# A change to a kernel

A Trainium2 kernel in raw Bass. Each change is traced through the code before it is run; then its result is given, and at the end why.

## The inputs

From the reference program:

~~~python
D_MODEL = 1024
BATCH = 1
SEQ = 256
DEPTH = 2
GRID_W = 64
CTX_LEN = 256
N_GROUPS = 4
GROUP_W = D_MODEL // N_GROUPS
HEADS = 4
HEAD_DIM = GROUP_W // HEADS
CHUNK = 128
DIFF_QK = HEAD_DIM // 2
ROT_HALF = DIFF_QK // 2
ROPE_THETA = 10000.0
Q_BLOCK = 128
D_FF = 2816
EPS = 1e-6
G_AU, G_AV, G_BX, G_BB, G_BC, G_CF, G_DQ, G_DK, G_DV = range(9)
IN_COLS = 9 * GROUP_W
KV_COL0 = G_DK * GROUP_W
DEPTH_2 = 1
MLSTM_HEADS = 4
MLSTM_DH = 128
MLSTM_W = MLSTM_HEADS * MLSTM_DH
MLSTM_GATES = 2 * 2 * MLSTM_HEADS
MLSTM_CHUNK = 128
ATTN_Q_HEADS = 8
ATTN_KV_HEADS = 2
ATTN_GROUP = ATTN_Q_HEADS // ATTN_KV_HEADS
ATTN_DH = 64
ATTN_Q_W = ATTN_Q_HEADS * ATTN_DH
ATTN_KV_W = ATTN_KV_HEADS * ATTN_DH
WINDOW = 128
ATTN_BLOCK = 128
ROPE_BASE = 10000.0
ROPE_AXIS_FREQS = ATTN_DH // 4
N_BRANCH = 2
IN_SIZES = (MLSTM_W, MLSTM_W, MLSTM_W, MLSTM_W, MLSTM_GATES,
            ATTN_Q_W, ATTN_KV_W, ATTN_KV_W, N_BRANCH * D_MODEL)
PEER_HEADS = 8
PEER_N_KEYS = 128
PEER_KEY_DIM = 256
def setup_inputs(seed=0):
    out = dict(first_inputs(seed))
    for name, value in second_inputs(seed + 1).items():
        if name != "x":
            out[name + "_2"] = value
    return out
def setup_inputs(seed=0):
    import zlib
    import numpy as np
    out = dict(_drawn_inputs(seed))
    spreads = {}
    factors = {'norm2_g': 2.895,
     'gmlp_bs': 5.136,
     'lambda_q1': 3.424,
     'lambda_q2': 4.065,
     'lambda_k2': 3.422,
     'subln_g': 4.718,
     'norm_mix_g_2': 2.935,
     'mlstm_norm_g_2': 17.555,
     'attn_q_norm_g_2': 8.0,
     'attn_k_norm_g_2': 8.0,
     'attn_sink_2': 8.0,
     'norm_ffn_g_2': 11.848}
    for name, (base, spread) in spreads.items():
        noise = np.random.default_rng([zlib.crc32(name.encode()), seed]).standard_normal(out[name].shape)
        drawn = base * np.exp(spread * noise) if base else spread * noise
        out[name] = __import__('jax').numpy.asarray(drawn.astype(out[name].dtype))
    for name, factor in factors.items():
        out[name] = (out[name] * factor).astype(out[name].dtype)
    return out
~~~

## The kernel

This version passes the check below. Parts that the changes do not touch are left out, as marked.

~~~python
import math
from contextlib import ExitStack
import numpy as np
import concourse.bass as bass
from concourse import mybir
F32 = mybir.dt.float32
F32R = mybir.dt.float32r
U32 = mybir.dt.uint32
ALU = mybir.AluOpType
ACT = mybir.ActivationFunctionType
AX_X = mybir.AxisListType.X
DEPTH = 2
EPS = 1e-6
NRAW = 4
# ... lines 15 to 24 left out
    def mark(self, *key):
        self.n += 1
        if key:
            self.values[key] = self.n
        return self.sem, 1
# ... lines 30 to 32 left out
    def then_inc(self, sem, n):
        return self
# ... lines 35 to 39 left out
    def wait_ge(self, signal, *key):
        if self.e is None:
            return
        n = signal.values[key]
        if self.passed.get(signal.name, 0) < n:
            self.passed[signal.name] = n
            self.e.wait_ge(signal.sem, n)
    def wait_sem(self, name, sem, n):
        if self.e is None:
            return
        if self.passed.get(name, 0) < n:
            self.passed[name] = n
            self.e.wait_ge(sem, n)
class Tensor(Engine):
    def mm(self, out, lhs, rhs, first, last, skip=False):
# ... lines 55 to 64 stand in the diff
        self.mm(out, ll, rh, False, False, skip)
        return self.mm(out, lh, rh, False, last, skip)
    def turn(self, out, src, eye):
        if self.e is None:
            return DRY
        return self.e.transpose(out, src, eye)
class Vector(Engine):
    def tt(self, out, a, b, op):
        return DRY if self.e is None else self.e.tensor_tensor(out, a, b, op)
    def ts(self, out, a, s0, s1, op0, op1=None):
        if self.e is None:
# ... lines 76 to 83 left out
    def copy(self, out, a):
        return DRY if self.e is None else self.e.tensor_copy(out, a)
# ... lines 86 to 89 left out
    def memset(self, out, v):
        return DRY if self.e is None else self.e.memset(out, v)
# ... lines 92 to 102 left out
    def copy(self, out, a, **kw):
        return DRY if self.e is None else self.e.activation(out, a, ACT.Copy, **kw)
class Ring:
    def __init__(self, at, names, until):
        self.at, self.n, self.names, self.until = list(at), 0, names, until
    def take(self, key, *release):
        i = self.at[self.n % len(self.at)]
        self.n += 1
        self.names[key] = i
        before = self.until.get(i)
        self.until[i] = release
        return i, before
def _fields(spec):
    at, out = 0, {}
    for name, n in spec:
        out[name] = (at, n)
# ... lines 119 to 125 stand in the diff
CST, NCST = _fields([("perm1", 128), ("cos1", 256), ("sin1", 256), ("dftn", 1024), ("cd", 128), ("sd", 128),
                     ("ws", 1024), ("bs", 512)])
CS2, NCS2 = _fields([("perm2", 128), ("cos2", 256), ("sin2", 256), ("cf", 512), ("cb", 512), ("win", 256),
                     ("sel", 512)])
class Box:
    pass
def weight_tiles(ins):
# ... lines 133 to 145 stand in the diff
            for what in fills_at(l, u):
                if what[0] == "four":
# ... lines 148 to 155 stand in the diff
            for m in range(8 * third, min(8 * third + 8, 22)):
                add(("wup", l, m), ins[f"wup{l}"][m])
                add(("wup", l, 22 + m), ins[f"wup{l}"][22 + m])
                if m == 0:
                    ada(l, 40, 48)
            n = 128 * min(8, 22 - 8 * third)
            for m in range(8):
                add(("wdn", l, third, m), ins[f"wdn{l}"][8 * third + m, :, 0:n], n)
                if third < 2:
                    ada(l + 1, 8 * third + m, 8 * third + m + 1)
    w2 = ins["win2"]
    ada(2, 16, 17)
    for i in (16, 17):
        add(("w2", i), w2[i], pool=2)
# ... lines 170 to 180 stand in the diff
        add(("wbr", m), ins["wbr2"][m])
    for m in range(8):
        add(("wout", 2, m), ins["wout2"][m])
    ada(2, 40, 41)
    for m in range(2):
        add(("wq", m), ins["wq2"][m])
    ada(2, 41, 48)
    for m in range(2, 16):
        add(("wq", m), ins["wq2"][m])
    for m in range(2):
        add(("keys", m), ins["keys2"][m], TILE, False)
    for m in range(128):
        add(("up", m), ins["ut2"][m], pool=1 if m >= 2 else False)
    for m in range(128):
        add(("down", m), ins["v2"][m])
# ... lines 196 to 213 left out
def ada_at(l, u):
    n = n_units(l)
    return 17 + 20 * u // n, 17 + 20 * (u + 1) // n
# ... lines 217 to 222 left out
def build(nc, ins, out):
    with ExitStack() as ctx:
        emit(nc, ctx, ins, out)
def emit(nc, ctx, ins, out):
    def sb(name, n, dt=F32, at=ctx):
        return at.enter_context(nc.sbuf_tensor(name, [128, n], dt))
    RAW = sb("RAW", NRAW * TILE)
    TH = sb("TH", NSPLIT * TILE, F32R)
    TL = sb("TL", NSPLIT * TILE, F32R)
    HXh = sb("HXh", 2048, F32R)
    HXl = sb("HXl", 2048, F32R)
    XX = sb("XX", 2048)
    PT = sb("P", NPAR)
# ... lines 236 to 242 stand in the diff
    HTl = sb("Hl", 4096, F32R, at=early)
    CT = sb("C", NCST, at=early)
    X = XT[:, :].rearrange("p (k t) -> p k t", k=8)
# ... lines 246 to 252 stand in the diff
    RT = [SQ[2][:, 0:256], SQ[2][:, 256:512]]
    layers = []
    for l in range(DEPTH):
        y, phase, temps = Box(), ExitStack(), ExitStack()
        y.MIX = sb(f"l{l}MIX", 4096, at=phase)[:, :].rearrange("p (k t) -> p k t", k=8)
        y.prob = [sb(f"l{l}prob{i}", 1024, at=temps) for i in range(2)]
        y.att = [sb(f"l{l}att{i}", 512, at=temps) for i in range(2)]
        y.attT = [sb(f"l{l}attT{i}", 512, at=temps) for i in range(2)]
        y.q, y.k, y.u, y.cv, y.o = (sb(f"l{l}{n}", 1024, at=temps)[:, :].rearrange("p (j t) -> p j t", j=2)
                                    for n in ("q", "k", "u", "cv", "o"))
        y.vd, y.va = (sb(f"l{l}{n}", 1024, at=temps)[:, :].rearrange("p (b c) -> p b c", b=4) for n in ("vd", "va"))
# ... lines 264 to 269 left out
        first = [t[:, :].rearrange("p (k t) -> p k t", k=4) for t in (HXh, HXl)]
        y.MIXh, y.MIXl = ([z[k // 4][:, k % 4, :] for k in range(8)] for z in zip(first, second))
# ... lines 272 to 304 left out
    early.close()
# ... lines 306 to 316 left out
    e.S = [upper(2048) for _ in range(2)]
# ... lines 318 to 329 left out
    PS = [ctx.enter_context(nc.psum_tensor(f"ps{i}", [128, 512], F32)) for i in range(8)]
    ADA_BANK = PS[7]
# ... lines 332 to 335 left out
    s_ring = [sem(f"ring_in{i}") for i in range(NRAW)]
    sems = {n: sem(n) for n in ("pe_done", "dve_done", "act_done", "pool_done")}
    values = {n: {} for n in sems}
    def par(name, a=0, b=None):
        at, n = PAR[name]
        return PT[:, at + a:at + (n if b is None else b)]
    def cst(name, a=0, b=None):
        at, n = (CST if name in CST else CS2)[name]
        return CT[:, at + a:at + (n if b is None else b)]
    eye, ones, iota = par("eye"), par("ones"), par("iota")
    order = weight_tiles(ins)
    at_tile = {t[0]: i for i, t in enumerate(order)}
    assert len(at_tile) == len(order)
    slot_of, user_of, before = {}, [None] * NSPLIT, {}
# ... lines 350 to 354 left out
    def raw(i):
        return RAW[:, (i % NRAW) * TILE:(i % NRAW) * TILE + order[i][2]]
# ... lines 357 to 360 left out
    def weights(i, n=128):
        return [v.rearrange("p (k m) -> p k m", m=n) for v in (high(i), low(i))]
    def adac(l, part, k, s):
# ... lines 364 to 368 left out
    def tensor_program(pe, s):
        P, D, A, G = s
        bank_until.clear()
        ring = [Ring(range(7), bank_of, bank_until)]
        squares = [0]
        def bank(key, *release):
            i, freed = ring[0].take(key, *release)
            if freed:
                pe.wait_ge(*freed)
            return PS[i]
        def fence(k):
# ... lines 380 to 409 stand in the diff
                pe.wait_ge(A, "square", squares[0])
                pe.mm(o[:, 0:t], lhs, SQ[square_in(tag, i)][:, 0:t], i == 0, i == n - 1)\
                    .then_inc(*P.mark("squared", squares[0]))
                squares[0] += 1
        def project(key, rhs, t, ready, *release):
            i = at_tile[key]
            split_done(i)
            o = bank(("z",) + key, *release)
            wh, wl = weights(i)
            for k in range(8):
                pe.wait_ge(*ready(k))
                last = pe.mm3(o[:, 0:t], (wh[:, k, :], wl[:, k, :]), rhs(k), k == 0, k == 7)
            last.then_inc(*P.mark("used", i))
        def project_two(keys, rhs, t, ready, *releases):
            two = [at_tile[key] for key in keys]
            o = []
            for i, key, release in zip(two, keys, releases):
                split_done(i)
                o.append(bank(("z",) + key, *release))
            for k in range(8):
                pe.wait_ge(*ready(k))
                for z, i in enumerate(two):
                    wh, wl = weights(i)
                    last = pe.mm3(o[z][:, 0:t], (wh[:, k, :], wl[:, k, :]), rhs(k), k == 0, k == 7)
# ... lines 434 to 437 left out
        def turn_rows(i, n, key, *release):
            pe.wait_ge(A, "tr", *key)
            o = bank(("row",) + key, *release)
            for tb in range(n):
                c = slice(128 * tb, 128 * tb + 128)
                last = pe.turn(o[:, c], TR[i][:, c], eye)
            last.then_inc(*P.mark("row", *key))
        ada(0, 0, 2)
        stats(("n1", 0), 8, 512, ones)
        ada(0, 2, 16)
        for l, y in enumerate(layers):
# ... lines 449 to 453 left out
            pe.mm(o[:, 0:2], ones[0:32, :], nlam_lp[0:32, :], True, True).then_inc(*P.mark("lam", l))
            if l:
                stats(("n1", l), 8, 512, ones)
# ... lines 457 to 466 left out
            def rope(name, j):
# ... lines 468 to 470 left out
                pe.mm(o[:, 0:256], cst("perm1"), src[:, j, 0:256], True, True).then_inc(*P.mark("rp", l, name, j))
# ... lines 472 to 483 left out
            def scores(n):
# ... lines 485 to 488 left out
                for mp in range(2):
                    o = bank(("s", l, n, mp), A, "exp", l, n, mp)
                    r = r0 + 32 * mp
                    last = pe.mm_at(o[:, 0:cols], y.q[r:r + 32, j, 256 * st + 128 * qb:256 * st + 128 * qb + 128],
                                    y.k[r:r + 32, j, k0:k0 + cols], (r, 0))
                last.then_inc(*P.mark("s", l, n))
            def fill(what):
                if what[0] == "mix_a":
# ... lines 497 to 499 left out
                    for tb in range(NTB):
                        for hh in range(2):
                            hd = 2 * j + hh
                            last = pe.mm(o[64 * hh:64 * hh + 64, 128 * tb:128 * tb + 128],
# ... lines 504 to 511 left out
                elif what[0] == "four2":
# ... lines 513 to 515 left out
                    for c in range(2):
                        last = pe.mm(o[:, :], y.fc[:, 2 * st + c, 128 * j:128 * j + 128],
# ... lines 518 to 521 left out
                    pe.mm(o[:, 0:256], cst("cd"), y.PQ[j][:, 0:256], True, False)
                    pe.mm(o[:, 0:256], cst("sd"), y.PQ[j][:, 256:512], False, True)\
# ... lines 524 to 530 left out
            for n, (st, qb, hd) in enumerate(units):
# ... lines 532 to 534 left out
                for c in range(nk):
                    last = pe.turn(o[:, 128 * c:128 * c + 128], y.att[n % 2][:, 128 * c:128 * c + 128], eye)
# ... lines 537 to 541 left out
                ada(l, *ada_at(l, n))
# ... lines 543 to 546 left out
                for c in range(nk):
                    tb = c + (0 if st == 0 else 2)
                    last = pe.mm(o[r0:r0 + 64, 0:128], y.vd[:, tb, 64 * hd:64 * hd + 64],
                                 y.attT[n % 2][:, 128 * c:128 * c + 128], c == 0, c == nk - 1)
                last.then_inc(*P.mark("o", l, n))
            for j in range(2):
                ada(l, 37 + j, 38 + j)
                stats(("o", l, j), 1, T, par("blk64"))
# ... lines 555 to 564 left out
            stats(("n2", l), 8, T, ones)
# ... lines 566 to 568 left out
            for third in range(3):
# ... lines 570 to 578 left out
                for i in range(8):
                    key = ("wdn", l, third, i)
                    w = at_tile[key]
                    split_done(w)
                    o = bank(("z",) + key, D, "res2", l, third, i)
                    wh, wl = weights(w)
                    for k, mm_ in enumerate(ms):
                        pe.wait_ge(D, "mid_low", l, mm_)
                        last = pe.mm3(o[:, 0:T], (wh[:, k, :], wl[:, k, :]),
# ... lines 588 to 592 left out
        stats(("final",), 8, 256, ones)
# ... lines 594 to 596 left out
        stats(("n1", 2), 8, 512, ones)
# ... lines 598 to 602 left out
        split_done(w)
        wh, wl = weights(w, 16)
        for g in range(4):
            o = bank(("gate_row", g), D, "gate_row", g, 1)
            for k in range(8):
                c = slice(4 * g, 4 * g + 4)
                pe.wait_ge(*h1(k))
                last = pe.mm3(o[0:4, :], (wh[:, k, c], wl[:, k, c]), (Hh[:, k, :], Hl[:, k, :]), k == 0, k == 7)
            last.then_inc(*P.mark("gate_row", g))
        P.note("used", w)
        def head_stats(c):
            stats(("head", c), 1, 512 if c == 4 else 256, par("blk64"))
        def head_rope(c):
# ... lines 616 to 618 left out
            pe.mm(o[:, 0:256], cst("perm2"), src, True, True).then_inc(*P.mark("hr", c))
# ... lines 620 to 636 left out
        def scores2(n):
# ... lines 638 to 641 left out
            pe.mm_at(o[:, :], m.qa[r:r + 64, c, 128 * qb:128 * qb + 128], m.ka[r:r + 64, :], (r, 0))\
                .then_inc(*P.mark("s2", n))
        def recur5(d):
            pe.wait_ge(D, "rec_cols", d)
            o = bank(("rec", d), D, "rec_t", d)
            for tb in range(4):
                last = pe.turn(o[:, 4 * tb:4 * tb + 4], m.spare[4 * d + 3][:, 128 * tb:128 * tb + 128], eye[0:4, 0:4])
# ... lines 649 to 664 left out
        for n, (c, kv, qb) in enumerate(a_units):
            pe.wait_ge(D, "att2", n)
            o = bank(("turn2", n), A, "attT2", n)
            for kc in range(4):
                last = pe.turn(o[:, 128 * kc:128 * kc + 128], m.prob[n % 3][:, 128 * kc:128 * kc + 128], eye)
# ... lines 670 to 681 left out
            for kc in range(4):
                last = pe.mm(o[r:r + 64, 0:128], m.vt[:, kc, 64 * kv:64 * kv + 64],
# ... lines 684 to 687 left out
        def lstm_scores(hd):
# ... lines 689 to 691 left out
            for tb in range(4):
                if tb % 2 == 0:
                    o = bank(("ls", hd, tb // 2), D, "weighed", hd, 1)
                last = pe.mm(o[:, 256 * (tb % 2):256 * (tb % 2) + 256], m.km[:, hd, 128 * tb:128 * tb + 128],
# ... lines 696 to 698 left out
        def row(hd, d):
# ... lines 700 to 702 left out
            pe.mm(o[:, :], cst("sel", 128 * hd, 128 * hd + 128)[0:4, :], m.keep[d][0:4, :], True, True)\
# ... lines 704 to 706 left out
        for hd in range(4):
            for d in range(2):
# ... lines 709 to 717 left out
                for which, c0 in (("num", 0), ("den", 256)):
                    for i, tb in enumerate((2, 3, 0, 1)):
                        lo, hi, _ = seen(d, tb)
                        lhs = m.vm[:, tb, 128 * hd:128 * hd + 128] if which == "num" else ones
                        last = pe.mm(o[:, c0 + lo:c0 + hi], lhs, m.PP[d][:, 256 * tb + lo:256 * tb + hi],
# ... lines 723 to 726 left out
        for z in range(2):
            stats(("lstm", z), 1, 512, ones)
        fence("merge")
        for mm_ in range(8):
# ... lines 731 to 734 left out
            split_done(w)
            wh, wl = weights(w)
            o = bank(("z", "wbr", mm_), D, "merged_a", mm_)
            for k in range(8):
                pe.wait_ge(D, "branch_low", k)
                last = pe.mm3(o[:, 256 * (k // 4):256 * (k // 4) + 256], (wh[:, k, :], wl[:, k, :]),
# ... lines 741 to 744 left out
                    lambda k: (D, "merge_low", k), D, "res1", 2, i)
        def hx(k):
            return e.HX[0][:, k, :], e.HX[1][:, k, :]
        def h3(k):
            return G, "h_low", "m2", 2, k
        stats(("n2", 2), 8, 256, ones)
        ada(2, 40, 41)
        project_two([("wq", 0), ("wq", 1)], hx, 256, h3, (A, "pq", 0), (A, "pq", 1))
        fence("experts")
        ada(2, 41, 48)
        for c in range(2, 16):
# ... lines 756 to 762 stand in the diff
                    o = bank(("ks", tb, q4), A, "ks", tb, q4)
                    for z in range(4):
                        c = 4 * q4 + z
                        last = pe.mm(o[:, 128 * z:128 * z + 128], e.q[:, c, 128 * tb:128 * tb + 128],
                                     raw(w)[:, 128 * (c % 8):128 * (c % 8) + 128], True, True)
                    last.then_inc(*P.mark("ks", tb, q4))
            P.note("used", w)
        u_ring, rest = Ring(range(3), bank_of, bank_until), Ring(range(3, 7), bank_of, bank_until)
        def up(lo, hi):
            ring[0] = u_ring
            for a in range(lo, hi):
                project(("up", a), hx, 256, h3, A, "gelu", a)
            ring[0] = rest
        def turn_choice(tb):
            pe.wait_ge(D, "chosen", tb)
            o = bank(("choice", tb), D, "choice", tb, 2)
            for z, v in enumerate((e.idA, e.idB, e.gsm)):
                last = pe.turn(o[:, 128 * z:128 * z + 128], v, eye)
# ... lines 781 to 788 left out
        for q in range(64):
# ... lines 790 to 794 left out
            for yy in range(4):
                c = slice(128 * yy, 128 * yy + 128)
                last = pe.mm(o[:, c], ob[:, c], oa[:, c], True, True)
# ... lines 798 to 801 left out
        for a in range(128):
            w = at_tile["down", a]
            split_done(w)
# ... lines 805 to 811 left out
        for tb in range(2):
            for half in range(2):
                o = bank(("turn_out", tb, half), A, "out", tb, half)
                pe.wait_ge(D, "added", 7)
                for z in range(4):
                    last = pe.turn(o[:, 128 * z:128 * z + 128], e.XP[:, 4 * half + z, 128 * tb:128 * tb + 128], eye)
# ... lines 818 to 826 left out
    def scalar_program(act, s):
        P, D, A, G = s
# ... lines 829 to 837 left out
        def highs(upto):
            while done[0] <= min(upto, len(order) - 1):
                i = done[0]
                done[0] += 1
                if not order[i][3]:
                    continue
                act.wait_sem(f"ring_in{i % NRAW}", s_ring[i % NRAW], 16 * (i // NRAW + 1))
                if before[i] is not None:
                    act.wait_ge(P, "used", before[i])
                act.copy(high(i), raw(i)).then_inc(*A.mark("high", i))
        def ada(b, lo, hi):
            for i in range(lo, hi):
                if i == 0:
# ... lines 851 to 866 stand in the diff
            for i, src in enumerate(srcs):
                j, n = square_in(tag, i), squares[0]
                if j in square_user:
                    act.wait_ge(P, "squared", square_user[j])
                act.act(SQ[j][:, 0:t], src, ACT.Square).then_inc(*A.mark("square", n))
                square_user[j] = n
                squares[0] += 1
            act.wait_ge(P, "squared", squares[0] - 1)
            if divided[0]:
                act.wait_ge(D, "rstd", *divided[0])
            divided[0] = tag
            act.act(STD[:, 0:t], ps("ss", *tag)[:, 0:t], ACT.Sqrt, bias=epsc, scale=1.0 / div)\
# ... lines 879 to 894 left out
        for l, y in enumerate(layers):
# ... lines 896 to 964 left out
            for n, (st, qb, hd) in enumerate(units):
# ... lines 966 to 974 left out
                ada(l, *ada_at(l, n))
# ... lines 976 to 989 left out
            for third in range(3):
                ms = range(8 * third, min(8 * third + 8, 22))
                for mm_ in ms:
# ... lines 993 to 1001 left out
                    act.copy(o, ps("z", "wup", l, mm_)[:, 0:T], scale=par(f"fconv{l}", 3 * mm_ + 1, 3 * mm_ + 2))\
# ... lines 1003 to 1048 left out
        def exps2(n):
# ... lines 1050 to 1058 left out
            act.act(es, par("sink", hd, hd + 1), ACT.Exp, bias=mx).then_inc(*A.mark("sink2", n))
# ... lines 1060 to 1106 left out
        for hd in range(4):
            for d in range(2):
                for tb in range(4):
                    n = 8 * hd + 4 * d + tb
                    lo, hi, _ = seen(d, tb)
                    dd = m.DD[n % 3]
                    act.wait_ge(D, "decay", n)
                    act.act(dd[:, lo:hi], dd[:, lo:hi], ACT.Exp).then_inc(*A.mark("decay", n))
# ... lines 1115 to 1160 left out
        def up(lo, hi):
            for a in range(lo, hi):
# ... lines 1163 to 1173 left out
        for q in range(64):
# ... lines 1175 to 1177 left out
            for yy in range(3):
                tk = 4 * q + yy
                last = act.act(oa[:, 128 * yy:128 * yy + 128], iota, ACT.Abs, scale=-1.0, bias=e.iA[:, tk:tk + 1])
                last.then_inc(*A.mark("apart", q, yy))
            act.wait_ge(A, "apart", q, 2)
            act.act(oa[:, 0:384], oa[:, 0:384], ACT.Relu, scale=-1.0, bias=ones[:, 0:1]).then_inc(*A.mark("hot_a", q))
# ... lines 1184 to 1197 left out
    def vector_program(dve, s):
        P, D, A, G = s
# ... lines 1200 to 1202 left out
            D.note("fence", k)
            for other in (P, A, G):
                dve.wait_ge(other, "fence", k)
        def used(*key):
            return "used", at_tile[key]
        def lows(upto):
            while done[0] <= min(upto, len(order) - 1):
                i = done[0]
                done[0] += 1
                if order[i][3] and not order[i][4]:
                    dve.wait_ge(A, "high", i)
# ... lines 1214 to 1224 stand in the diff
                    dve.wait_ge(P, "adac", b, g)
                    dve.tt(ADAS[b % 2][:, 8 * g:8 * g + 8].rearrange("p (m c) -> p m c", c=2),
                           ps("adac", b, g)[:, 0:8].rearrange("p (m c) -> p m c", c=2),
                           bias.rearrange("p (m o) -> p m o", o=1).to_broadcast([128, 4, 2]), ALU.add)\
                        .then_inc(*D.mark("ada", b, g))
        def scales(tag, l, name, part, slot):
            o = MOD[:, 16 * slot:16 * slot + 16].rearrange("p (m c) -> p m c", c=2)
            src = ADAS[l % 2][:, 16 * part:16 * part + 16].rearrange("p (m c) -> p m c", c=2)
            dve.wait_ge(D, "ada", l, 2 * part + 1)
            dve.ts(o, src, 1.0, None, ALU.add).then_inc(*D.mark("scale1", *tag))
            dve.wait_ge(D, "scale1", *tag)
            dve.tt(o, o, par(name).rearrange("p (m o) -> p m o", o=1).to_broadcast([128, 8, 2]), ALU.mult)\
                .then_inc(*D.mark("scale", *tag))
        def stats(tag, t):
# ... lines 1239 to 1241 left out
            dve.recip(RSTD[:, 0:t], STD[:, 0:t]).then_inc(*D.mark("rstd", *tag))
        def modulated(tag, l, slot, shift, t, streams):
# ... lines 1244 to 1247 left out
            for k in range(8):
# ... lines 1249 to 1251 left out
                dve.tt(v, X[:, k, 0:t], RSTD[:, 0:t], ALU.mult).then_inc(*D.mark("h_norm", *tag, k))
                dve.wait_ge(D, "h_norm", *tag, k)
                for st in streams:
                    vs = v[:, 256 * st:256 * st + 256]
                    dve.ts(vs, vs, MOD[:, 16 * slot + 2 * k + st:16 * slot + 2 * k + st + 1], adac(l, shift, k, st),
                           ALU.mult, ALU.add).then_inc(*D.mark("h_mod", *tag, k, st))
        def residual(key, o, l, row, gate, streams):
            for st in streams:
                x = X[:, row, 256 * st:256 * st + 256]
                last = dve.stt(x, o[:, 256 * st:256 * st + 256], adac(l, gate, row, st), x, ALU.mult, ALU.add)
                last.then_inc(*D.mark(*(key if st == streams[-1] else ())))
        def conv_taps(key, o, src, w, n):
            ov, sv = o.rearrange("p (s t) -> p s t", t=256), src.rearrange("p (s t) -> p s t", t=256)
            dve.stt(ov[:, :, 1:256], sv[:, :, 0:255], w(0), ov[:, :, 1:256], ALU.mult, ALU.add)\
                .then_inc(*D.mark(*key, "before"))
            dve.wait_ge(D, *key, "before")
# ... lines 1268 to 1273 stand in the diff
        ada(0, 2, 16)
        dve.wait_sem("x_in", s_x, 16)
        for l, y in enumerate(layers):
            lam_init = 0.8 - 0.6 * math.exp(-0.3 * l)
            strs, units = streams_of(l), units_of(l)
            T = 256 * len(strs)
            NTB = T // 128
            scales(("m1", l), l, f"n1g{l}", 1, 0)
            lm = par(f"lam{l}")
            dve.tt(nlam_lp[0:32, :], lm[0:32, 0:2], lm[0:32, 2:4], ALU.mult).then_inc(*D.mark("lp", l))
            dve.wait_ge(A, "le", l)
            dve.tt(nlam, nlam_le[:, 1:2], nlam_le[:, 0:1], ALU.subtract).then_inc(*D.mark("nlam0", l))
            dve.wait_ge(D, "nlam0", l)
            dve.ts(nlam, nlam, -lam_init, None, ALU.add).then_inc(*D.mark("nlam", l))
            dve.ts(sg, par(f"subln{l}"), 1.0 - lam_init, None, ALU.mult).then_inc(*D.mark("sg", l))
# ... lines 1289 to 1362 left out
            def fill(what):
# ... lines 1364 to 1383 left out
                elif what[0] == "gate":
# ... lines 1385 to 1391 left out
                    if g == 4:
                        bx, o = y.bx[:, j, 0:T], y.cv[:, j, 0:T]
                        def tap(i):
                            return par(f"sconv{l}", 3 * j + i, 3 * j + i + 1)
# ... lines 1396 to 1407 left out
            for n in range(len(units)):
# ... lines 1409 to 1414 left out
                ada(l, *ada_at(l, n))
# ... lines 1416 to 1418 left out
            for j in range(2):
# ... lines 1420 to 1422 left out
                dve.stt(y.MIX[:, 6 + j, 0:T], y.o[:, j, 0:T], sg, RSTD[:, 0:T], ALU.mult, ALU.mult)\
# ... lines 1424 to 1429 left out
            for k in range(8):
                dve.wait_ge(A, "mix_high", l, k)
                dve.tt(y.MIXl[k][:, 0:T], y.MIX[:, k, 0:T], y.MIXh[k][:, 0:T].bitcast(F32), ALU.subtract)\
# ... lines 1433 to 1443 left out
            for third in range(3):
                ms = range(8 * third, min(8 * third + 8, 22))
                for mm_ in ms:
# ... lines 1447 to 1451 left out
                    def tap(i):
                        return par(f"fconv{l}", 3 * mm_ + i, 3 * mm_ + i + 1)
# ... lines 1454 to 1462 left out
                    dve.tt(y.MIDl[:, mm_ % 8, 0:T], o, y.MIDh[:, mm_ % 8, 0:T].bitcast(F32), ALU.subtract)\
# ... lines 1464 to 1474 left out
        for k in range(8):
            dve.stt(X[:, k, 0:256], X[:, k, 0:256], par("finalg", k, k + 1), RSTD[:, 0:256], ALU.mult, ALU.mult)\
# ... lines 1477 to 1487 left out
        for g in range(4):
# ... lines 1489 to 1492 left out
            for half in range(2):
                src = o[:, 256:512] if half == 0 else o[:, 0:256]
                dve.ts(v[:, 256 * half:256 * half + 256], src[:, ::-1] if d else src, par("gbias", g, g + 1)[0:4, :],
                       None, ALU.add).then_inc(*D.mark("gate_row", g, half))
        def head_norm(c):
# ... lines 1498 to 1501 left out
            dve.stt(dst, dst, par("kg" if c == 4 else "qg"), RSTD[:, 0:t], ALU.mult, ALU.mult)\
# ... lines 1503 to 1528 left out
        def softmax2(n):
# ... lines 1530 to 1542 left out
            dve.stt(mx, mx, SCALE2, par("sink", hd, hd + 1), ALU.mult, ALU.max).then_inc(*D.mark("max2_sink", n))
            dve.wait_ge(D, "max2_sink", n)
            dve.ts(mx, mx, -1.0, None, ALU.mult).then_inc(*D.mark("max2", n))
        def normal2(n):
# ... lines 1547 to 1549 left out
            dve.tt(rc, sm, es, ALU.add).then_inc(*D.mark("sum2", n))
            dve.wait_ge(D, "sum2", n)
# ... lines 1552 to 1560 left out
        def recurrence(d, step):
# ... lines 1562 to 1566 left out
            elif step == 2:
# ... lines 1568 to 1570 left out
                dve.tt(gf, gf, t1, ALU.subtract).then_inc(*D.mark("rec_f", d))
# ... lines 1572 to 1574 left out
                dve.tt(gi, gi, t2, ALU.subtract).then_inc(*D.mark("rec_i", d))
# ... lines 1576 to 1620 left out
        def times(hd, d, tb):
            n = 8 * hd + 4 * d + tb
            lo, hi, cut = seen(d, tb)
            dd = m.DD[n % 3]
            o = m.PP[d][:, 256 * tb + lo:256 * tb + hi]
# ... lines 1626 to 1629 left out
            dve.stt(o, ps("ls", hd, tb // 2)[:, 256 * (tb % 2) + lo:256 * (tb % 2) + hi], SCALE3, dd[:, lo:hi],
# ... lines 1631 to 1649 left out
        last = None
        for hd in range(4):
            for d in range(2):
                for tb in range(4):
                    n = 8 * hd + 4 * d + tb
                    lo, hi, _ = seen(d, tb)
# ... lines 1656 to 1659 left out
                    dve.ts(m.DD[n % 3][:, lo:hi], m.RB[d][:, lo:hi], m.cT[:, 16 * d + 4 * tb + hd:16 * d + 4 * tb + hd + 1],
# ... lines 1661 to 1671 left out
        for z in range(2):
            stats(("lstm", z), 512)
            dve.wait_ge(D, "rstd", "lstm", z)
            for hd in (2 * z, 2 * z + 1):
                v = m.mT[:, hd, :]
                dve.stt(v, v, par("mng", hd, hd + 1), RSTD[:, 256 * (hd % 2):256 * (hd % 2) + 256], ALU.mult, ALU.mult)\
# ... lines 1678 to 1684 left out
        for k in range(8):
            dve.wait_ge(A, "branch_high", k)
            dve.tt(m.BRl[:, k, :], m.mT[:, k, :] if k < 4 else m.aT[:, k - 4, :], m.BRh[:, k, :].bitcast(F32),
                   ALU.subtract).then_inc(*D.mark("branch_low", k))
        for mm_ in range(8):
# ... lines 1690 to 1702 left out
            dve.tt(m.MGl[:, mm_, :], o, m.MGh[:, mm_, :].bitcast(F32), ALU.subtract).then_inc(*D.mark("merge_low", mm_))
# ... lines 1704 to 1729 left out
        def pick(tb):
# ... lines 1731 to 1753 left out
            dve.tt(g3, c3, c3[:, :, 0:1].to_broadcast([128, 8, 16]), ALU.subtract).then_inc(*D.mark("above", tb))
# ... lines 1755 to 1761 left out
            for z, f, to in ((0, fa, e.idA), (1, fb, e.idB)):
# ... lines 1763 to 1765 left out
                io = iota[:, 0:16].rearrange("p (o j) -> p o j", o=1).to_broadcast([128, 128, 16])
# ... lines 1767 to 1796 left out
        for q in range(64):
# ... lines 1798 to 1801 left out
            for yy in range(3):
                tk = 4 * q + yy
                dve.ts(ob[:, 128 * yy:128 * yy + 128], iota, e.iB[:, tk:tk + 1], e.gT[:, tk:tk + 1], ALU.is_equal,
# ... lines 1805 to 1809 left out
        for a in range(129):
            if a < 128:
# ... lines 1812 to 1814 left out
                dve.tt(e.WP[a % 3][1], e.GG[:, a, :], e.WP[a % 3][0].bitcast(F32), ALU.subtract)\
# ... lines 1816 to 1819 left out
        for k in range(8):
            o = e.XP[:, k, :]
            dve.stt(o, ps("y", k // 2)[:, 256 * (k % 2):256 * (k % 2) + 256], adac(2, 5, k, 0), o, ALU.mult, ALU.add)\
                .then_inc(*D.mark("added", k))
    def gpsimd_program(pool, s):
        P, D, A, G = s
# ... lines 1826 to 1830 left out
        def lows(upto):
            while done[0] <= min(upto, len(order) - 1):
                i = done[0]
                done[0] += 1
                if order[i][3] and order[i][4]:
# ... lines 1836 to 1838 left out
                    pool.tt(low(i), raw(i), high(i).bitcast(F32), ALU.subtract).then_inc(*G.mark("low", i))
        def low_rows(tag, t, dst, streams):
            for k in range(8):
                pool.wait_ge(A, "h_high", *tag, k)
                pool.wait_ge(D, "h_mod", *tag, k, streams[-1])
                pool.tt(dst[0][:, k, 0:t], VT[k % 2][:, 0:t], dst[1][:, k, 0:t].bitcast(F32), ALU.subtract)\
                    .then_inc(*G.mark("h_low", *tag, k))
        pool.wait_sem("par_in", s_par, 16)
        for l in range(DEPTH):
            lows(at_tile["wada", l, 16] + AHEAD)
            low_rows(("m1", l), 512, (Hl, Hh), [0, 1])
            lows(at_tile["wada", l, 39] + AHEAD)
# ... lines 1851 to 1863 left out
        for q in range(64):
            oa, ob = e.oh[q % 4]
            tk = 4 * q + 3
            if q > 3:
                pool.wait_ge(P, "gates", q - 4)
            pool.ts(oa[:, 384:512], iota, e.iA[:, tk:tk + 1], None, ALU.is_equal).then_inc(*G.mark("hot_a4", q))
            pool.ts(ob[:, 384:512], iota, e.iB[:, tk:tk + 1], e.gT[:, tk:tk + 1], ALU.is_equal, ALU.mult)\
                .then_inc(*G.mark("hot_b4", q))
        G.note("lent")
    def sync_program(sp, s):
        P, D, A, G = s
# ... lines 1875 to 1881 stand in the diff
            if key == ("win", 1, 12):
                for sig in (D, A):
                    sp.wait_ge(sig, "x2_free", 1)
                sp.e.dma_start(X[:, :, 256:512], ins["ctx2t"].rearrange("p (k t) -> p k t", k=8)).then_inc(s_ctx2, 16)
            if key == ("wup", 1, 2):
                for sig in (P, D, A):
                    sp.wait_ge(sig, "cst_free", 1)
                sp.e.dma_start(CT[:, 0:NCS2], ins["cs2"]).then_inc(s_cs2, 16)
            if i >= NRAW:
                last = i - NRAW
                if not order[last][3]:
# ... lines 1893 to 1895 left out
                if first_down + AHEAD <= i < first_down + AHEAD + NRAW:
                    for sig in (P, D, A, G):
                        sp.wait_ge(sig, "lent")
            sp.e.dma_start(raw(i), src).then_inc(s_ring[i % NRAW], 16)
# ... lines 1900 to 1904 left out
        return [Signal(n, sems[n], values[n]) for n in ("pe_done", "dve_done", "act_done", "pool_done")]
# ... lines 1906 to 1918 left out
    def _(e_):
        vector_program(Vector(e_), real)
    @block.scalar
    def _(e_):
        scalar_program(Scalar(e_), real)
    @block.gpsimd
    def _(e_):
        gpsimd_program(Vector(e_), real)
def _cols(v):
    return np.ascontiguousarray(v.reshape(-1, 128).T)
def _tiles(w, cols=128):
# ... lines 1930 to 1935 stand in the diff
        at, n = (CST if name in CST else CS2)[name]
        (c if name in CST else c2)[:v.shape[0], at:at + n] = v.reshape(v.shape[0], n)
    p = np.arange(128)
    t = np.arange(256)
    row, col = (t // 64).astype(np.float32), (t % 64).astype(np.float32)
    d = p % 32
    j = d % 16
    perm = np.zeros((128, 128), np.float32)
    perm[np.where(j < 8, p + 8, p - 8), p] = np.where(j < 8, -1.0, 1.0)
    put("perm1", perm)
    inv = (np.float32(10000.0) ** (-np.arange(0, 16, 2, dtype=np.float32) / np.float32(16))).astype(np.float32)
    ang = np.where((d // 16 == 0)[:, None], row[None, :], col[None, :]) * inv[j % 8][:, None]
    put("cos1", np.cos(ang.astype(np.float32)))
    put("sin1", np.sin(ang.astype(np.float32)))
    d = p % 64
    perm = np.zeros((128, 128), np.float32)
    perm[np.where(d < 32, p + 32, p - 32), p] = np.where(d < 32, -1.0, 1.0)
    put("perm2", perm)
    inv = (np.float32(10000.0) ** (-np.arange(16, dtype=np.float32) / np.float32(16))).astype(np.float32)
    i = d % 32
    ang = np.where((i < 16)[:, None], row[None, :], col[None, :]) * inv[i % 16][:, None]
    put("cos2", np.cos(ang.astype(np.float32)))
    put("sin2", np.sin(ang.astype(np.float32)))
    n = np.arange(256)
    th = 2 * np.pi * ((n[:, None] * n[None, :]) % 256) / 256
    cs = np.concatenate([np.cos(th), np.sin(th)], axis=1) / 16
    put("dftn", cs.reshape(2, 128, 512).transpose(1, 0, 2).reshape(128, 1024).astype(np.float32))
    n = np.arange(64)
# ... lines 1964 to 1966 left out
    put("cd", z.astype(np.float32))
    z = np.zeros((128, 128))
    z[:64, :64] = z[64:, 64:] = -np.sin(th) / 8
    put("sd", z.astype(np.float32))
    s = 128 * np.arange(2)[None, :, None] + p[:, None, None]
    put("cf", (t[None, None, :] >= s).astype(np.float32).reshape(128, 512))
    put("cb", (t[None, None, :] <= s).astype(np.float32).reshape(128, 512))
    q, k = p[:, None], p[None, :]
    win = np.concatenate([np.where(k + 128 - q <= 128, 0.0, -1e30), np.where(q + 128 - k <= 128, 0.0, -1e30)], axis=1)
    put("win", win.astype(np.float32))
    sel = np.zeros((4, 4, 128), np.float32)
    for r in range(4):
        sel[r, r, :] = 1.0
    put("sel", sel.reshape(4, 512))
    return c, c2
def kernel(**inputs):
    import concourse.bacc as _bacc
    from concourse.bass_utils import run_bass_kernel_spmd as _run
    v = {k: np.asarray(a) for k, a in inputs.items()}
    pa = np.zeros((128, NPAR), np.float32)
    def put(name, a):
        at, n = PAR[name]
        pa[:a.shape[0], at:at + n] = a.reshape(a.shape[0], n)
    put("eye", np.eye(128, dtype=np.float32))
# ... lines 1991 to 1997 stand in the diff
    put("finalg", _cols(v["final_g"]))
    for l in range(DEPTH):
        put(f"bada{l}", _cols(v["b_ada"][l]))
        put(f"n1g{l}", _cols(v["norm1_g"][l]))
        put(f"n2g{l}", _cols(v["norm2_g"][l]))
        put(f"sconv{l}", v["sconv_w"][l].reshape(3, 2, 128).transpose(2, 1, 0))
        put(f"subln{l}", np.concatenate([v["subln_g"][l]] * 2)[:, None])
        put(f"fconv{l}", v["ffn_conv_w"][l].reshape(3, 22, 128).transpose(2, 1, 0))
        put(f"lam{l}", np.stack([v[n][l] for n in ("lambda_q1", "lambda_q2", "lambda_k1", "lambda_k2")], axis=1))
    put("bada2", _cols(v["b_ada_2"][0]))
    put("n1g2", _cols(v["norm_mix_g_2"][0]))
    put("n2g2", _cols(v["norm_ffn_g_2"][0]))
    put("gbias", v["b_mgates_2"][0].reshape(4, 4).T)
    put("mng", _cols(v["mlstm_norm_g_2"][0]))
    put("qg", np.concatenate([v["attn_q_norm_g_2"][0]] * 2)[:, None])
    put("kg", np.concatenate([v["attn_k_norm_g_2"][0]] * 2)[:, None])
    put("sink", np.tile(v["attn_sink_2"][0], (128, 1)))
    def toks(a):
        return a.reshape(256, 8, 128).transpose(2, 1, 0)
    c1, c2 = _constants()
    at, n = CST["ws"]
    c1[:, at:at + n] = v["gmlp_ws"].transpose(3, 0, 1, 2).reshape(128, 1024)
    at, n = CST["bs"]
    c1[:, at:at + n] = np.repeat(v["gmlp_bs"].reshape(2, 2, 2, 1, 128), 64, axis=3).reshape(2, 2, 128, 128)\
        .transpose(2, 0, 1, 3).reshape(128, 512)
    arr = {"par": pa, "cst": c1, "cs2": c2}
# ... lines 2024 to 2037 stand in the diff
    arr["wg2"] = w[:, 2048:2064].reshape(8, 128, 16).transpose(1, 0, 2).reshape(128, 128)
    arr["wbr2"] = _tiles(np.concatenate([v["w_branch_m_2"][0], v["w_branch_a_2"][0][qo]], axis=0))
    arr["wout2"] = _tiles(v["w_out_2"][0])
    arr["wq2"] = _tiles(v["peer_w_query_2"][0])
    arr["keys2"] = v["peer_sub_keys_2"][0].reshape(2, 8, 128, 128).transpose(0, 3, 1, 2).reshape(2, 128, 1024)
    arr["ut2"] = np.ascontiguousarray(v["peer_u_2"][0].reshape(128, 128, 8, 128).transpose(0, 3, 2, 1)
                                      .reshape(128, 128, 1024))
    arr["v2"] = np.ascontiguousarray(v["peer_v_2"][0].reshape(128, 128, 1024))
    nc = _bacc.Bacc("TRN2", target_bir_lowering=False, num_devices=1)
    feeds, args = {}, {}
    for name, a in arr.items():
        a = np.ascontiguousarray(a)
# ... lines 2050 to 2055 left out
~~~

## The check

Each version is built for the chip and then run in the instruction-level simulator with its race detector on. The run must end, and the outputs must be finite and agree with the reference within bounds. A version can fail by a data race, a semaphore race, a deadlock, NaN or inf, wrong values, a read of memory that it has not written, or a refusal by the build. The simulator fills memory that was never written with NaN and refuses most reads of bytes that still belong to an earlier tile. The race detector takes semaphore waits and drains, with what follows from them, as order. Queue order serves between TensorE's matmuls and transposes, except in the row-tile case below; on another engine it does not order a compute instruction's write after an earlier compute instruction's read, whatever the distance. It also counts as data races, when nothing orders them, two engines on one PSUM bank and 32-partition quadrant, reads included; two matmuls from different row tiles of one tiling mode into one bank and quadrant; and two Pool instructions in which different Q7 cores both read or both write the same 16 partitions, the cores being counted from each operand's start partition. A wait on an engine's compute instruction covers its earlier compute instructions. Most reads of SBUF or PSUM bytes last written under another tensor's name are refused, padding included.

## Change 1, to the kernel above

~~~diff
--- before.py
+++ after.py
@@ -55,10 +55,10 @@
         if self.e is None:
             return DRY
         return self.e.matmul(out, lhs, rhs, start=first, stop=last, skip_group_check=skip)
-    def mm_at(self, out, lhs, rhs, at):
+    def mm_at(self, out, lhs, rhs, at, first=True, last=True):
         if self.e is None:
             return DRY
-        return self.e.matmul(out, lhs, rhs, start=True, stop=True, tile_position=at)
+        return self.e.matmul(out, lhs, rhs, start=first, stop=last, tile_position=at)
     def mm3(self, out, lhs, rhs, first, last, skip=False):
         (lh, ll), (rh, rl) = lhs, rhs
         self.mm(out, lh, rl, first, False, skip)
@@ -119,7 +119,7 @@
         at += n
     return out, at
 PAR, NPAR = _fields(
-    [("eye", 128), ("ones", 128), ("blk64", 128), ("iota", 128), ("sum2", 2), ("c1", 16), ("c2", 16), ("finalg", 8)]
+    [("eye", 128), ("ones", 128), ("blk64", 128), ("iota", 128), ("pick8", 8), ("c1", 16), ("c2", 16), ("finalg", 8)]
     + [(f"{n}{l}", k) for l in range(DEPTH) for n, k in
        (("bada", 48), ("n1g", 8), ("n2g", 8), ("sconv", 6), ("subln", 1), ("fconv", 66), ("lam", 4))]
     + [("bada2", 48), ("n1g2", 8), ("n2g2", 8), ("gbias", 4), ("mng", 4), ("qg", 1), ("kg", 1), ("sink", 8)])
@@ -133,13 +133,13 @@
     order = []
     def add(key, src, n=TILE, split=True, pool=False):
         order.append((key, src, n, split, pool and len(order) % pool == 0))
-    def ada(b, lo, hi, pool=False):
+    def ada(b, lo, hi):
         for i in range(lo, hi):
-            add(("wada", b, i), ins[f"wada{b}"][i], pool=pool)
+            add(("wada", b, i), ins[f"wada{b}"][i], split=False)
     ada(0, 0, 16)
     for l in range(DEPTH):
         win, n = ins[f"win{l}"], n_units(l)
-        ada(l, 16, 17, 2 if l else False)
+        ada(l, 16, 17)
         for i in (0, 1, 2, 3, 12, 13, 14, 15, 16, 17):
             add(("win", l, i), win[i], pool=2)
         for u in range(n):
@@ -148,8 +148,8 @@
                     add(("win", l, 10 + what[1]), win[10 + what[1]], pool=2)
                 if what[0] == "gate":
                     add(("win", l, 2 * what[1] + what[2]), win[2 * what[1] + what[2]], pool=2)
-            ada(l, *ada_at(l, u), 2)
-        ada(l, 37, 40, 2)
+            ada(l, *ada_at(l, u))
+        ada(l, 37, 40)
         for i in range(8):
             add(("wout", l, i), ins[f"wout{l}"][i])
         for third in range(3):
@@ -170,11 +170,11 @@
     add(("wg",), ins["wg2"], 128, pool=2)
     for i in (18, 19, 20, 21):
         add(("w2", i), w2[i], pool=2)
-    ada(2, 17, 18, 2)
+    ada(2, 17, 18)
     for u in range(16):
         add(("w2", M_TILES[u]), w2[M_TILES[u]], pool=2)
-        ada(2, 18 + u, 19 + u, 2)
-    ada(2, 34, 40, 2)
+        ada(2, 18 + u, 19 + u)
+    ada(2, 34, 40)
     for m in range(8):
         add(("w2", 22 + m), w2[22 + m])
         add(("w2", 30 + m), w2[30 + m])
@@ -236,7 +236,7 @@
     ADAS = [sb(f"ADA{i}", 96) for i in range(2)]
     MOD = sb("MOD", 64)
     SM = sb("SM", 56)
-    CC = sb("CC", 32, F32R)
+    AROW = [sb(f"AROW{i}", 128) for i in range(2)]
     early = ExitStack()
     XT = sb("X", 4096, at=early)
     HTh = sb("Hh", 4096, F32R, at=early)
@@ -246,7 +246,7 @@
     Hh = HTh[:, :].rearrange("p (k t) -> p k t", k=8)
     Hl = HTl[:, :].rearrange("p (k t) -> p k t", k=8)
     SQ = [sb(f"SQ{i}", 512, at=early) for i in range(3)]
-    STD, RSTD, arow = (sb(n, 512, at=early) for n in ("STD", "RSTD", "AROW"))
+    STD, RSTD = (sb(n, 512, at=early) for n in ("STD", "RSTD"))
     epsc, SC, nlam_lp, nlam_le, nlam, sg = (SM[:, a:b] for a, b in
                                             ((0, 1), (8, 24), (24, 26), (26, 28), (28, 29), (29, 30)))
     VT = TR = SQ[0:2]
@@ -380,30 +380,30 @@
             P.note("fence", k)
             for other in (D, A, G):
                 pe.wait_ge(other, "fence", k)
+        def loaded(i):
+            pe.wait_sem(f"ring_in{i % NRAW}", s_ring[i % NRAW], 16 * (i // NRAW + 1))
         def split_done(i):
             pe.wait_ge(G if order[i][4] else D, "low", i)
         def ada(b, lo, hi):
             for i in range(lo, hi):
-                w = at_tile["wada", b, i]
+                w, g = at_tile["wada", b, i], i // 4
                 if i == 0:
-                    pe.wait_ge(D, "cc_low", b)
-                split_done(w)
-                if i % 4 == 0 and (b or i):
-                    pe.wait_ge(A, "arow", *((b, i // 4 - 1) if i else (b - 1, 11)))
-                wh, wl = weights(w)
-                o = ADA_BANK[0:4, 128 * (i % 4):128 * (i % 4) + 128]
-                for k in range(8):
-                    c = CC[:, 4 * k:4 * k + 4]
-                    pe.mm(o, c, wl[:, k, :], k == 0, False)
-                    last = pe.mm(o, c, wh[:, k, :], False, k == 7)
+                    pe.wait_ge(D, "ada_zero")
+                    pe.wait_ge(A, "sc", b)
+                loaded(w)
+                if i % 4 == 0 and 12 * b + g:
+                    pe.wait_ge(A, "arow", *divmod(12 * b + g - 1, 12))
+                for kk in range(2):
+                    k = 2 * (i % 4) + kk
+                    for z in range(4):
+                        last = pe.mm_at(ADA_BANK[32 * z:32 * z + 2, 0:128], SC[:, 2 * k:2 * k + 2],
+                                        raw(w)[:, 512 * kk + 128 * z:512 * kk + 128 * z + 128], (0, 32 * z),
+                                        k == 0, k == 7)
                 last.then_inc(*P.mark("used", w))
                 if (g := columns_after(i)) is not None:
                     pe.wait_ge(A, "arow", b, g)
                     t = bank(("adac", b, g), D, "ada", b, g)
-                    for z in range(4):
-                        last = pe.mm(t[:, 2 * z:2 * z + 2], arow[0:4, 128 * z:128 * z + 128], par("sum2")[0:4, :],
-                                     True, True)
-                    last.then_inc(*P.mark("adac", b, g))
+                    pe.mm(t[:, 0:8], AROW[g % 2][:, :], par("pick8"), True, True).then_inc(*P.mark("adac", b, g))
         def stats(tag, n, t, lhs):
             o = bank(("ss",) + tag, A, "std", *tag)
             for i in range(n):
@@ -756,7 +756,7 @@
             project(("wq", c), hx, 256, h3, A, "pq", c)
         for half in range(2):
             w = at_tile["keys", half]
-            pe.wait_sem(f"ring_in{w % NRAW}", s_ring[w % NRAW], 16 * (w // NRAW + 1))
+            loaded(w)
             pe.wait_ge(A, "pq", 15)
             for tb in range(2):
                 for q4 in (2 * half, 2 * half + 1):
@@ -851,16 +851,14 @@
                     if b:
                         act.wait_ge(P, *used("wada", b - 1, 47))
                     act.act(SC, par(["c1", "c1", "c2"][b]), ACT.Silu).then_inc(*A.mark("sc", b))
-                    act.wait_ge(A, "sc", b)
-                    c4 = CC[:, :].rearrange("p (k h) -> p k h", h=2)
-                    act.copy(c4[:, :, 0:1], SC.rearrange("p (k o) -> p k o", o=1)).then_inc(*A.mark("cc_high", b))
                 highs(at_tile["wada", b, i] + AHEAD)
                 if i % 4 == 3:
                     g = i // 4
                     act.wait_ge(P, *used("wada", b, i))
-                    if b or g:
-                        act.wait_ge(P, "adac", *((b, g - 1) if g else (b - 1, 11)))
-                    act.copy(arow[0:4, :], ADA_BANK[0:4, :]).then_inc(*A.mark("arow", b, g))
+                    if 12 * b + g > 1:
+                        act.wait_ge(P, "adac", *divmod(12 * b + g - 2, 12))
+                    act.copy(AROW[g % 2][:, :], ADA_BANK[:, 0:128])\
+                        .then_inc(*A.mark("arow", b, g))
         def stats(tag, srcs, t, div, *ready):
             if ready:
                 act.wait_ge(*ready)
@@ -1214,11 +1212,6 @@
                     dve.tt(low(i), raw(i), high(i).bitcast(F32), ALU.subtract).then_inc(*D.mark("low", i))
         def ada(b, lo, hi):
             for i in range(lo, hi):
-                if i == 0:
-                    dve.wait_ge(A, "cc_high", b)
-                    c4 = CC[:, :].rearrange("p (k h) -> p k h", h=2)
-                    dve.tt(c4[:, :, 1:2], SC.rearrange("p (k o) -> p k o", o=1), c4[:, :, 0:1].bitcast(F32),
-                           ALU.subtract).then_inc(*D.mark("cc_low", b))
                 lows(at_tile["wada", b, i] + AHEAD)
                 if (g := columns_after(i)) is not None:
                     bias = par(["bada0", "bada1", "bada2"][b], 4 * g, 4 * g + 4)
@@ -1268,6 +1261,7 @@
             dve.stt(ov[:, :, 0:255], sv[:, :, 1:256], w(2), ov[:, :, 0:255], ALU.mult, ALU.add)\
                 .then_inc(*D.mark(*key))
         dve.wait_sem("par_in", s_par, 16)
+        dve.memset(ADA_BANK[:, :], 0.0).then_inc(*D.mark("ada_zero"))
         dve.memset(epsc, EPS).then_inc(*D.mark("eps"))
         ada(0, 0, 2)
         stats(("n1", 0), 512)
@@ -1875,7 +1869,7 @@
         sp.e.dma_start(PT[:, :], ins["par"]).then_inc(s_par, 16)
         first_down = at_tile["down", 0]
         for i, (key, src, n, split, by_pool) in enumerate(order):
-            if i == 3:
+            if i == 0:
                 sp.e.dma_start(XT[:, :], ins["xt"]).then_inc(s_x, 16)
             if i == 18:
                 sp.e.dma_start(CT[:, :], ins["cst"]).then_inc(s_cst, 16)
@@ -1930,6 +1924,8 @@
     k, n = w.shape
     return np.ascontiguousarray(w.reshape(k // 128, 128, n // cols, cols).transpose(2, 1, 0, 3)
                                 .reshape(n // cols, 128, (k // 128) * cols))
+def _pairs(w):
+    return np.ascontiguousarray(w.reshape(4, 2, 128, 12, 512).transpose(3, 0, 2, 1, 4).reshape(48, 128, 1024))
 def _constants():
     c, c2 = np.zeros((128, NCST), np.float32), np.zeros((128, NCS2), np.float32)
     def put(name, v):
@@ -1991,7 +1987,7 @@
     put("ones", np.ones((128, 128), np.float32))
     p_ = np.arange(128)
     put("blk64", (p_[:, None] // 64 == p_[None, :] // 64).astype(np.float32))
-    put("sum2", np.array([[1, 0], [1, 0], [0, 1], [0, 1]], np.float32))
+    put("pick8", (p_[:, None] == (32 * (np.arange(8) // 2) + np.arange(8) % 2)[None, :]).astype(np.float32))
     put("iota", np.tile(np.arange(128, dtype=np.float32), (128, 1)))
     put("c1", np.stack([_cols(v["c"][0]), _cols(v["c_ctx"])], axis=2))
     put("c2", np.stack([_cols(v["c_2"][0]), _cols(v["c_ctx_2"])], axis=2))
@@ -2024,14 +2020,14 @@
     arr["xt"] = np.concatenate([toks(v["x"][0]), toks(v["ctx"][0])], axis=2).reshape(128, 4096)
     arr["ctx2t"] = toks(v["ctx_2"][0]).reshape(128, 2048)
     for l in range(DEPTH):
-        arr[f"wada{l}"] = _tiles(v["w_ada"][l])
+        arr[f"wada{l}"] = _pairs(v["w_ada"][l])
         arr[f"win{l}"] = _tiles(v["w_in"][l])
         arr[f"wout{l}"] = _tiles(v["w_out"][l])
         arr[f"wup{l}"] = _tiles(v["ffn_w_up"][l])
         wd = np.zeros((3072, 1024), np.float32)
         wd[:2816] = v["ffn_w_down"][l]
         arr[f"wdn{l}"] = wd.reshape(3, 8, 128, 8, 128).transpose(0, 3, 2, 1, 4).reshape(24, 128, 1024)
-    arr["wada2"] = _tiles(v["w_ada_2"][0])
+    arr["wada2"] = _pairs(v["w_ada_2"][0])
     w = v["w_in_2"][0]
     qo = np.concatenate([np.arange(64 * h, 64 * h + 64) for c in range(4) for h in (c, c + 4)])
     arr["win2"] = _tiles(np.concatenate([w[:, 0:2048], w[:, 2064:2576][:, qo], w[:, 2576:]], axis=1))
~~~

### Trace

1. Hunks in order.
- `mm_at` gains `first`, `last`.
- `PAR`: `sum2` (2 columns) becomes `pick8` (8).
- `weight_tiles`: `wada` tiles get `split=False` and no pool; the callers drop the pool argument.
- `CC` is removed; `AROW0`, `AROW1` ([128,128] fp32) are added in `ctx`; the 512-column `arow` leaves `early`.
- TensorE: new `loaded(i)`. `ada` reads `SC` and `raw(w)` directly, into four column tiles of `ADA_BANK` (PS[7]), then runs one `pick8` matmul per group.
- The `keys` wait becomes `loaded(w)`.
- ScalarE: the `cc_high` copy and `act.wait_ge(A, "sc", b)` are removed; the `AROW[g % 2]` copy reads all 128 partitions.
- VectorE: the `cc_low` block is removed; `memset(ADA_BANK)` is added with mark `ada_zero`.
- SyncE: the `xt` DMA moves from i == 3 to i == 0.
- Host: `_pairs`, `pick8`, `wada` layouts.

2. Layout. `w_ada` is [1024, 6144]. `reshape(4,2,128,12,512).transpose(3,0,2,1,4)` gives tile i = 4g + a, element [p, 512kk + c] = w[128(2a+kk) + p, 512g + c]. The device uses k = 2(i%4) + kk, which matches. `SC[:, 2k:2k+2]` holds the two streams of chunk k, since `c1` is stacked [128, 8, 2]. Slice z lands on partitions 32z..32z+1: `AROW[32z+s, c]` = ada[s, 512g + 128z + c]. `pick8` column j selects row 32(j//2) + j%2, so `t[c, 2z+s]` is that value. The old code produced the same layout, read as `(m c)` with c=2. For i=0, k=0,1; for i=6, g=1, k=4,5; for i=47, g=11, k=6,7. Indices agree.

3. Accumulation flags. Four groups are open in bank 7, each with `start` at k == 0. Does one clear another's bits? The Trainium skill, PSUM — Partial Sum Buffer, says `first_mm` clears the bank only on the quadrants written, and groups in different quadrants are independent. Each z writes 2 partitions of quadrant z only. All four use row position 0, so they are column tiles of one row tile. The column position 32z equals the output's start partition, including 96. Operands are plain fp32 in SBUF. Other matmuls between the tiles of one group use banks of `range(7)`, never bank 7.

4. Unwritten PSUM. The copy reads `ADA_BANK[:, 0:128]`, all partitions, while matmuls write eight rows. The memset zeroes the rest. TensorE waits on `ada_zero` at i == 0, ScalarE waits on `P "used"`, so the read follows the memset. Zero rows meet zero entries of `pick8`, and no NaN arises. `AROW[g % 2]` is written in full before the `adac` matmul, which waits on `"arow", b, g`.

5. Bank 7 against ScalarE. The first matmul of group n = 12b+g waits on `arow` of n−1 (n=1 waits (0,0); n=12 waits (0,11); n=35 waits (2,10)). The copy of group g waits on `used` of tile 4g+3, the last matmul of the group. The two engines never overlap in the bank.

6. `AROW` reuse. Twelve groups per block is even, so parity alternates across b. The copy for n waits on `adac` n−2, the last reader of that buffer (n=2 waits (0,0); n=13 waits (0,11)). The old code waited on n−1, so this wait is met earlier and cannot block more. `columns_after` is left out.

7. `SC`. TensorE is now its reader. The write for b waits on `used("wada", b-1, 47)`, the mark on the last reading matmul. TensorE waits on `A "sc"` at i == 0. Both directions are closed.

8. Removed waits. `act.wait_ge(A, "sc", b)` and `dve.wait_ge(A, "cc_high", b)` are gone. On VectorE the neighbours are now `memset(ADA_BANK)` and `memset(epsc)`, which touch different memories. Does anything order the `epsc` memset against its reader? The `Sqrt` in ScalarE `stats` reads `bias=epsc`. The mark `"eps"` exists; its waiter is in left-out lines. The diff removes no wait on it. VectorE's reads of `par` follow `wait_sem("par_in")`. TensorE's read of `pick8` follows `ada_zero`, which itself follows `par_in`.

9. Ring slots of `RAW`. SyncE reuses slot i%4 after tile i−4 is released. For `not order[last][3]` the branch body is left out; that branch exists for unsplit tiles, and `wada` tiles carry `P.mark("used", w)` on their last matmul, which gives it a key. `loaded(w)` waits 16(w//4+1): w=0 gives 16 on `ring_in0`, w=5 gives 32 on `ring_in1`, w=15 gives 64 on `ring_in3`. Each slot has one DMA in flight.

10. Deadlock by look-ahead. `highs(upto)` for split tile j waits for its DMA, which now can wait on TensorE using unsplit tile j−4. Is ScalarE ever asked for that before it supplies what TensorE needs? In ScalarE `ada`, `highs(at_tile["wada", b, i] + AHEAD)` runs before the `arow` copy. Tiles 0..15 are `wada 0,0..15`, tile 16 is `wada 0,16`, and tile 17 is the first split tile, `win 0,0`.
- At i, ScalarE asks up to tile i + AHEAD. Tile 17 needs tile 13 used. Tile 13 needs `arow(0,2)`, copied at i=11, after `highs(11+AHEAD)`. This blocks only if AHEAD ≥ 6.
- With AHEAD ≤ 4, the DMA that `highs(w+AHEAD)` waits for needs TensorE to have used at most tile w. At i%4 == 0, tile w needs `arow` g−1, issued at i−1, already past.
- The same holds for VectorE `lows`: `D "ada"` for group g follows `lows(w+AHEAD)`, and TensorE needs it only seven ring banks later.
- AHEAD and NSPLIT are left out. The line `first_down + AHEAD <= i < first_down + AHEAD + NRAW` does not fix the value. The printed lines show no cycle.

11. Split-slot bookkeeping (`slot_of`, `before`) is built in left-out lines. `highs` skips unsplit tiles and `lows` tests `order[i][3]` first. Fewer split tiles means `before[j]` lies further back in the order, so that wait loosens. `len(order) % pool` is unchanged for the other tiles, since the tile count is the same.

12. Lifetime and space. `AROW` and `SC` lie in `ctx`, so `ada(2, 41, 48)` after `early.close()` touches no freed buffer. In `ctx`, growth is 1024 − 128 + 24 = 920 bytes per partition; `early` shrinks by 2048 bytes. The late phase grows by 920 bytes. Its allocations and `upper` are left out, so the total cannot be formed.

13. The `xt` DMA at i == 0 writes `XT` with its own semaphore `s_x`, and has no earlier accessor. Readers still wait for `x_in` at 16.

14. Weighing. No fault follows from the printed lines. The riskiest new access is ScalarE's whole-partition read of `ADA_BANK`, closed by `pe.wait_ge(D, "ada_zero")` together with `act.wait_ge(P, *used("wada", b, i))`. The remaining risks rest on unseen lines: a look-ahead cycle through `RAW` (AHEAD), late-phase space, and the `eps` waiter. The forecast is a pass.

Verdict before the run: it passes the check (chance of passing: 66 in 100).

### Result

The version passed the check. It also gave the right result on a Trainium2 chip.

## Why change 1 passed

A near version failed with a data race:

~~~text
PsumBankConflict: PSUM bank conflict (core 0): Activation READ(ps7) and the earlier PE WRITE(ps7) both use PSUM bank 7, partitions 0-31, and nothing orders them: the earlier instruction is PE instruction #53 and engine Activation is only synchronized with PE instructions through #40.
Prior Instruction I-1454 :  PE Matmult out=[dt.float32@ps7_set+128:[[512, 2], [1, 128]]] in=[dt.float32@RAW_set+1536:[[4096, 128], [1, 128]], dt.float32@SM_set+14:[[56, 128], [1, 2]]] start_tensor_calc=False stop_tensor_calc=False tile_size=(128, 32) tile_position=(0, 0) 
[cut]
~~~

From that version to this one:

~~~diff
--- before.py
+++ after.py
@@ -392,11 +392,10 @@
                     pe.wait_ge(A, "sc", b)
                 loaded(w)
-                if i % 4 == 0 and 12 * b + g > 3:
-                    pe.wait_ge(A, "arow", *divmod(12 * b + g - 4, 12))
-                c0 = 128 * (g % 4)
+                if i % 4 == 0 and 12 * b + g:
+                    pe.wait_ge(A, "arow", *divmod(12 * b + g - 1, 12))
                 for kk in range(2):
                     k = 2 * (i % 4) + kk
                     for z in range(4):
-                        last = pe.mm_at(ADA_BANK[32 * z:32 * z + 2, c0:c0 + 128], SC[:, 2 * k:2 * k + 2],
+                        last = pe.mm_at(ADA_BANK[32 * z:32 * z + 2, 0:128], SC[:, 2 * k:2 * k + 2],
                                         raw(w)[:, 512 * kk + 128 * z:512 * kk + 128 * z + 128], (0, 32 * z),
                                         k == 0, k == 7)
@@ -859,5 +858,5 @@
                     if 12 * b + g > 1:
                         act.wait_ge(P, "adac", *divmod(12 * b + g - 2, 12))
-                    act.copy(AROW[g % 2][:, :], ADA_BANK[:, 128 * (g % 4):128 * (g % 4) + 128])\
+                    act.copy(AROW[g % 2][:, :], ADA_BANK[:, 0:128])\
                         .then_inc(*A.mark("arow", b, g))
         def stats(tag, srcs, t, div, *ready):
~~~

The weak spot is bank 7, which TensorE writes and ScalarE reads once per group. Two waits alternate the engines:
- TensorE, before each group after the first: `pe.wait_ge(A, "arow", *divmod(12 * b + g - 1, 12))`.
- ScalarE, before its copy: `act.wait_ge(P, *used("wada", b, i))`.

The rule is in the Trainium skill, PSUM — Partial Sum Buffer: two engines on one bank and quadrant collide even at disjoint columns. The message agrees.

The near version rotated columns with `c0 = 128 * (g % 4)` and waited on group n−4 only for n > 3, so this line held back none of groups 1 to 3 for a copy. I-1454 decodes as follows:
- `ps7_set+128` gives g % 4 = 1.
- `SM_set+14` is 8 + 2k, so k = 3.
- `RAW_set+1536` is slot 1 plus 512, so kk = 1, z = 0.

That fits tile 5 of block 0. Sixteen matmuls, eight of `stats` and sixteen more make #40 the last of tile 3; tile 4 takes 41 to 48, and #53 follows tile 5's first four. The unnamed reader is therefore likely group 0's copy of columns 0:128: different bytes, same bank and quadrant. On a chip that page predicts `PSUM_COLLISION` if they overlap (not run). The passing version also ran right on a chip.

The trace in hindsight. The forecast was right. Step 5 decided it by closing both directions on bank 7; step 14 ranked the unwritten-partition read as riskiest instead, whereas the near run points at step 5's wait.

Step 10 is false in "TensorE needs it only seven ring banks later": TensorE also depends on `D "ada"` through `scales`, `h_mod` and `h_low`, which `h3` waits on.

Steps 6, 8, 9, 10, 11, 12 and 13 rested partly on left-out lines. The pass settles their doubts for this run: no look-ahead deadlock, enough late-phase space for 920 more bytes, no race on `epsc`, and safe release of unsplit ring slots.

To carry over. When accumulation groups take turns in one PSUM bank that ScalarE evacuates, check that each group's first matmul waits for the previous group's copy. Moving groups to different columns of the same bank and quadrant does not replace that wait.
